# A change to a kernel

A Trainium2 kernel in raw Bass. Each change is traced through the code before it is run; then its result is given, and at the end why.

## The inputs

From the reference program:

~~~python
D_MODEL = 1024
BATCH = 1
SEQ = 256
DEPTH = 2
HEAD_DIM = 64
N_SB_HEADS = 12
SB_WIDTH = N_SB_HEADS * HEAD_DIM
N_MEM_HEADS = 4
MEM_WIDTH = N_MEM_HEADS * HEAD_DIM
MEM_TOKENS = 256
MIX_WIDTH = SB_WIDTH + MEM_WIDTH
POOL_WINDOWS = (2, 4, 8, 16)
N_POOL_GROUPS = len(POOL_WINDOWS)
POOL_WIDTH = SB_WIDTH
POOL_GROUP = POOL_WIDTH // N_POOL_GROUPS
D_FF = -(-8 * D_MODEL // (3 * 256)) * 256
SB_BLOCK = 128
N_A_LAYERS = DEPTH // 2
N_B_LAYERS = DEPTH - N_A_LAYERS
EPS = 1e-6
DEPTH_2 = 1
N_HEADS_A = 8
N_IDX_HEADS = 8
IDX_DIM = 32
TOPK_TOKENS = 256
N_HEADS_B = 8
N_KV_GROUPS_B = 2
HEADS_PER_GROUP = N_HEADS_B // N_KV_GROUPS_B
CMP_BLOCK = 32
CMP_STRIDE = 16
CMP_HIDDEN = 128
SLC_BLOCK = 64
N_SLC_BLOCKS = 16
WINDOW = 512
FORCED_SCORE = 1.0e4
N_BUCKETS = 32
MAX_DISTANCE = 128
D_FF_2 = 4 * D_MODEL
Q_BLOCK_A = 128
Q_BLOCK_B = 64
W_QA = N_HEADS_A * HEAD_DIM
W_KA = HEAD_DIM
W_VA = HEAD_DIM
W_QI = N_IDX_HEADS * IDX_DIM
W_KI = IDX_DIM
W_WI = N_IDX_HEADS
def setup_inputs(seed=0):
    out = dict(first_inputs(seed))
    for name, value in second_inputs(seed + 1).items():
        if name != "x":
            out[name + "_2"] = value
    return out
def setup_inputs(seed=0):
    import zlib
    import numpy as np
    out = dict(_drawn_inputs(seed))
    spreads = {}
    factors = {'mem_norm': 8.0,
     'kv_norm': 2.841,
     'b_norm_mix': 4.897,
     'norm_mix_2': 3.283,
     'cmp_pe_k_2': 8.0,
     'cmp_pe_v_2': 3.078,
     'norm_mlp_2': 3.141,
     'norm_final_2': 2.727}
    for name, (base, spread) in spreads.items():
        noise = np.random.default_rng([zlib.crc32(name.encode()), seed]).standard_normal(out[name].shape)
        drawn = base * np.exp(spread * noise) if base else spread * noise
        out[name] = __import__('jax').numpy.asarray(drawn.astype(out[name].dtype))
    for name, factor in factors.items():
        out[name] = (out[name] * factor).astype(out[name].dtype)
    return out
~~~

## The kernel

This version passes the check below. Parts that the changes do not touch are left out, as marked.

~~~python
import math
from contextlib import ExitStack
import numpy as np
import concourse.bass as bass
from concourse import mybir
S = 256
D = 1024
P = 128
KC = D // P
FF1 = 2816
FF2 = 4096
SB = 768
# ... lines 13 to 26 left out
JOBS = [("in", 4, 2, "dve"), ("mem_a", 2, 1, "act"), ("mem_b", 2, 1, "act"), ("a_out", 4, 2, "dve"),
        ("a_gu", 22, 11, "dve"), ("a_down", 11, 2, "dve"), ("kv", 6, 3, "act"), ("q", 4, 2, "dve"),
        ("b_out", 4, 2, "dve"), ("b_gu", 22, 11, "dve"), ("b_down", 11, 2, "dve"), ("front", 6, 3, "act"),
        ("cmp_k", 1, 0, ""), ("front_rest", 1, 1, "act"), ("cmp_v", 1, 0, ""), ("front_a", 2, 1, "act"),
        ("gates", 8, 4, "act"), ("branch_b", 2, 2, "dve"),
        ("branch_a", 2, 2, "dve"), ("out2", 4, 2, "dve"), ("up2", 16, 8, "dve"), ("down2", 16, 2, "dve")]
U0, G0, EMPTIED_BY, PAIR = {}, {}, [], []
# ... lines 34 to 49 left out
def emptied(g, engine):
    return EMPTIED_BY[:g + 1].count(engine)
# ... lines 52 to 61 left out
def build(nc, A):
    fp32, f32r, i32 = mybir.dt.float32, mybir.dt.float32r, mybir.dt.int32
    ACT, ALU, AX = mybir.ActivationFunctionType, mybir.AluOpType, mybir.AxisListType
    ctx = ExitStack()
    with ctx:
# ... lines 67 to 146 left out
        ps = ctx.enter_context(nc.psum_tensor("ps", [P, 8, 512], fp32))
# ... lines 148 to 152 left out
        s_gact, s_gdve = sem("groups_emptied_act"), sem("groups_emptied_dve")
# ... lines 154 to 166 left out
        s_qk, s_qkc = sem("qk_transposed"), sem("qk_copied")
        s_lg, s_m, s_e, s_p = sem("logits"), sem("row_max"), sem("exps"), sem("probs")
# ... lines 169 to 178 left out
        s_clr = sem("cmp_logits_read")
        s_uarg, s_tanh = sem("gelu_arg"), sem("gelu_tanh")
        s_clg, s_clm, s_cex, s_cp, s_cpt, s_cptc = (sem(n) for n in ("cmp_logits", "cmp_shifted", "cmp_exps",
            "cmp_probs", "cmp_probsT", "cmp_probsT_copied"))
        s_gb, s_ix, s_rl, s_ac = (sem(n) for n in ("head_gates", "index_products", "index_relu",
# ... lines 184 to 207 left out
        def bank(b, lo=0, hi=512):
            return ps[:, b, lo:hi]
        def both(t, cols, lo, n=512):
# ... lines 211 to 234 left out
        cmx, csum, crec = (tiny[:, 32 + 16 * n:48 + 16 * n] for n in range(3))
        gb = tiny[:, 80:128]
# ... lines 237 to 254 left out
        pc_v = pc[:, :].rearrange("p (h n) -> p h n", h=16)[:, :, 0:15]
# ... lines 256 to 278 left out
        def _(sp):
# ... lines 280 to 327 left out
            for j in range(2):
                load(U0["front_a"] + j, 0, A["front"][j * P:(j + 1) * P, :])
# ... lines 330 to 341 left out
        def _(pool):
# ... lines 343 to 396 left out
            pool.wait_ge(s_gact, emptied(G0["front"] + 1, "act"))
            copied(X_KC, C_KC + HD, -HD, HD)
            copied(X_VC, C_VC + HD, -HD, HD)
            pool.wait_ge(s_gact, emptied(G0["front"] + 2, "act"))
# ... lines 401 to 403 left out
            pool.wait_ge(s_gact, emptied(G0["front_rest"], "act"))
            copied(X_KW, C_KW + HD, -HD, HD)
            pool.wait_ge(s_sel, 1)
            for h in range(8):
                if h == 6:
                    pool.wait_ge(s_m, A0["nsa"] + 16)
                for T, (lo, hi) in enumerate(CAUSAL):
                    b0 = 384 * h + TABLE_J0 + 128 * T
                    ins = nc.gpsimd.tensor_tensor(sel_strip(h, lo, hi), strip[:, b0:b0 - (hi - lo):-1], sel[:, lo:hi],
                                                  ALU.add)
# ... lines 414 to 418 left out
        def _(act):
# ... lines 420 to 422 left out
            def link(ins):
                chain[0] += 1
                ins.then_inc(s_act, 1)
                act.wait_ge(s_act, chain[0])
# ... lines 427 to 452 left out
            def enter_norm(norm, prev, set_, dsts, following, rows_first=False, squares_first=False):
# ... lines 454 to 459 left out
                act.wait_ge(s_gdve, emptied(G0[prev], "dve"))
# ... lines 461 to 464 left out
                act.wait_ge(s_gdve, emptied(G0[prev] + 1, "dve"))
# ... lines 466 to 492 left out
            def empty_group(g, view, norm, func=ACT.Copy, hi=512):
# ... lines 494 to 496 left out
                ins.then_inc(s_gact, 1)
# ... lines 498 to 539 left out
            def q_copy(k, dst, b, scale):
                act.wait_ge(s_qk, k)
                A_(dst, bank(b), ACT.Copy, scale=scale).then_inc(s_qkc, 1)
# ... lines 543 to 569 left out
            def corrections(job, counted, bs, b_of):
                if not isinstance(b_of, int) or b_of >= 2:
                    act.wait_ge(s_gdve, emptied(G0[job] - 1, "dve") + b_of - 1)
# ... lines 573 to 631 left out
            def sb_softplus(p):
                if p == 0:
                    for e in range(2):
                        act.wait_ge(s_abs, e + 1)
                        v = sb_half(sbE, 0, e)
                        link(A_(v, v, ACT.Exp))
# ... lines 638 to 718 left out
            split_hi(U0["front_a"])
# ... lines 720 to 725 left out
            split_hi(U0["front_a"] + 1)
            act.wait_ge(s_gact, emptied(G0["front_rest"], "act"))
            A_(gb.rearrange("p (t n) -> p t n", t=2), both(front, W_FRONT, C_GB, 24), ACT.Exp, scale=-1.0)\
# ... lines 729 to 743 left out
            front_block("front_a", 0, U0["front_a"] + 2, 0)
            q_copy(11, ch(TT, 14, 2), 7, 1.0)
            act.wait_ge(s_clm, 1)
            A_(pc_v, pc_v, ACT.Exp).then_inc(s_cex, 1)
# ... lines 748 to 751 left out
            n, a0 = len(CAUSAL_PAIRS), A0["nsa"]
            for p in range(n + 3):
                if p >= 4 and p % 2 == 0:
                    for end in ends_of(p - 4):
                        pair_hi(end, s_pv, a0 + 2 * p - 4)
                if 2 <= p < n + 2:
                    act.wait_ge(s_pv, a0 + 2 * p - 6)
                    for e in range(2):
                        act.wait_ge(s_pt, a0 + 2 * p - 3 + e)
# ... lines 761 to 763 left out
                if p < n:
                    for e in range(2):
                        a = a0 + 2 * p + e
# ... lines 767 to 782 left out
            act.wait_ge(s_gact, emptied(G0["gates"] + 3, "act"))
# ... lines 784 to 831 left out
        def _(dve):
            V = nc.vector
            chain = [0]
            def link(ins):
                chain[0] += 1
                ins.then_inc(s_dve, 1)
                dve.wait_ge(s_dve, chain[0])
# ... lines 839 to 848 left out
            def inverse_rms(name, tile=None):
# ... lines 850 to 852 left out
                link(V.scalar_tensor_tensor(v, ssq[:, 0:2][:, at], EPS, ssq[:, 2:4][:, at], ALU.add, ALU.add))
                link(V.tensor_scalar(y.bitcast(i32), v.bitcast(i32), -0.5, float(0x5F3759DF), ALU.mult, ALU.add))
                link(V.scalar_tensor_tensor(g, v, -0.5, y, ALU.mult, ALU.mult))
                for step in range(3):
                    link(V.tensor_tensor(e, g, y, ALU.mult))
                    ins = V.scalar_tensor_tensor(y, e, 1.5, y, ALU.add, ALU.mult)
                    if step < 2:
                        ins.then_inc(s_dve, 1)
                        chain[0] += 1
                        link(V.scalar_tensor_tensor(g, e, 1.5, g, ALU.add, ALU.mult))
# ... lines 863 to 881 left out
            def add_to_x(name, units, nb):
                half_done(name, nb, units)
                if name in ("a_down", "b_down"):
                    for T in range(2):
                        v = tok(x_sb, D, T)[:, 512 * nb:512 * nb + 512]
                        ins = V.scalar_tensor_tensor(v, bank(2 * PAIR[G0[name] + nb] + T), rst[name[0] + "_ffn"][:, T:T + 1], v,
                                                     ALU.mult, ALU.add)
# ... lines 889 to 891 left out
                V.tensor_tensor(v, v, pair_banks(PAIR[G0[name] + nb]), ALU.add).then_inc(s_gdve, 1)
# ... lines 893 to 921 left out
            def mem_max(stage, h):
                dve.wait_ge(s_lg, A0[stage] + h + 1)
                V.tensor_reduce(m_max[h], bank(MEM_L[h // 2] + h % 2).rearrange("p (t n) -> p t n", t=2),
                                AX.X, ALU.max, negate=True).then_inc(s_m, 1)
            def mem_norm(stage, h):
                dve.wait_ge(s_e, A0[stage] + h + 1)
                link(V.reciprocal(m_rec[h], m_sum[h]))
# ... lines 929 to 939 left out
            link(V.memset(cw[:, 60:80], 0.0))
            dve.wait_ge(s_idn, 2)
            V.tensor_tensor(stack, ident[0:60, 0:30], ident[0:60, 30:60], ALU.add).then_inc(s_stk, 1)
# ... lines 943 to 985 left out
            dve.wait_ge(s_gdve, emptied(G0["in"] + 1, "dve"))
            dve.wait_ge(s_blank, N_BLANK)
            def window_sum(dst, src, c0, w):
                link(V.tensor_tensor(dst[:, c0:, w - 1:], src[:, c0:, w - 1:], src[:, c0:, w // 2 - 1:S + PAD - w // 2],
                                     ALU.add))
# ... lines 991 to 1042 left out
            def gated_dve(name, done, norm):
                def body(bs, i, entry=False):
# ... lines 1045 to 1054 left out
                    V.tensor_tensor(slices(t), quad_banks(bs % 2, 0, S), slices(c_), ALU.add).then_inc(s_gdve, 1)
                    dve.wait_ge(s_gdve, emptied(G0[name] - 1, "dve") + b_of + 1)
# ... lines 1057 to 1109 left out
            def sb_plus(p, heads=(0, 1)):
                for e in heads:
# ... lines 1112 to 1114 left out
                    V.scalar_tensor_tensor(sb_half(sbL, p, e), bank(SB_BANK[p % 3] + e, 0, 384), 0.0,
                                           sb_half(sbE, p, e), ALU.max, ALU.add).then_inc(s_sbl, 1)
# ... lines 1117 to 1164 left out
            link(inverse_rms("mix2"))
# ... lines 1166 to 1169 left out
            def x2_assemble(n):
                dve.wait_ge(s_x2t, n + 1)
                for par in range(2):
                    for g in range(2):
# ... lines 1174 to 1180 left out
                        ins = V.tensor_tensor(dst, src, pe_, ALU.add)
# ... lines 1182 to 1186 left out
            x2_assemble(0)
            x2_assemble(1)
            x2_lo(0)
            split_lo(U0["front_rest"], n=8 * 192)
            x2_lo(1)
            split_lo(U0["cmp_v"])
            dve.wait_ge(s_gact, emptied(G0["front"] + 2, "act"))
            V.tensor_scalar(wi.rearrange("p (t n) -> p t n", t=2), both(front, W_FRONT, C_WI, 8), (8 * 32) ** -0.5, None,
                            ALU.mult).then_inc(s_wi, 1)
            split_lo(U0["front_a"])
            def index_sum(h):
                dve.wait_ge(s_rl, h + 1)
                dve.wait_ge(*((s_ac, h) if h else (s_wi, 1)))
                for T, (lo, hi) in enumerate(CAUSAL):
                    r = pt[:, 512 * (h % 2) + lo:512 * (h % 2) + hi]
                    s_ = sc[:, lo:hi]
                    w = wi[:, 8 * T + h:8 * T + h + 1]
                    if h == 0:
                        ins = V.tensor_scalar(s_, r, w, None, ALU.mult)
                    else:
                        ins = V.scalar_tensor_tensor(s_, r, w, s_, ALU.mult, ALU.add)
                ins.then_inc(s_ac, 1)
            index_sum(0)
            index_sum(1)
            index_sum(2)
            index_sum(3)
            split_lo(U0["front_a"] + 1)
            dve.wait_ge(s_gbe, 1)
            link(V.tensor_scalar(gb, gb, -NEG, 1.0, ALU.min, ALU.add))
            V.reciprocal(gb, gb).then_inc(s_gb, 1)
            dve.wait_ge(s_hid, 1)
            link(V.tensor_copy(ga1, bank(7, 0, 60)))
            link(V.tensor_tensor(ga2, ga1, ga1, ALU.mult))
            link(V.tensor_scalar(ga2, ga2, 0.044715, 1.0, ALU.mult, ALU.add))
            link(V.tensor_tensor(ga2, ga2, ga1, ALU.mult))
            V.tensor_scalar(ga2, ga2, float(np.sqrt(2.0 / np.pi)), -40.0, ALU.mult, ALU.max).then_inc(s_uarg, 1)
            index_sum(4)
            index_sum(5)
            dve.wait_ge(s_tanh, 1)
            link(V.tensor_scalar(gth, gth, 1.0, None, ALU.add))
            link(V.reciprocal(gth, gth))
            V.tensor_tensor(gel, gth, ga1, ALU.mult).then_inc(s_gel, 1)
            index_sum(6)
            index_sum(7)
            n, a0 = len(CAUSAL_PAIRS), A0["nsa"]
            replaced = 0
            def top_found():
                if replaced:
                    dve.wait_ge(s_dve, replaced)
                for T, (lo, hi) in enumerate(CAUSAL):
                    ins = V.max(top8[:, 8 * T:8 * T + 8], sc[:, lo:hi])
                return marked(ins)
            def top_taken(found):
                dve.wait_ge(s_dve, found)
                for T, (lo, hi) in enumerate(CAUSAL):
                    ins = V.match_replace(sc[:, lo:hi], top8[:, 8 * T:8 * T + 8], sc[:, lo:hi], TAKEN)
                return marked(ins)
            dve.wait_ge(s_strip, 32)
            dve.wait_ge(s_ac, 8)
            for T, (lo, hi) in enumerate(CAUSAL):
                ins = V.tensor_tensor(sc[:, lo:hi], sc[:, lo:hi], caus[:, 256 * T:256 * T + hi - lo], ALU.add)
            ins.then_inc(s_cau, 1)
            split_lo(U0["gates"])
            split_lo(U0["gates"] + 1)
            dve.wait_ge(s_clg, 1)
            for T in range(2):
                for odd in range(2):
                    v = pc[:, 256 * T:256 * T + 256].rearrange("p (h z n) -> p h z n", h=4, z=2)[:, :, odd, 0:15]
                    at = (8 + odd) * 384 + 224 + 128 * T
                    b_ = strip[:, at:at + 1]
                    b_ = bass.AP(b_.tensor, b_.offset, [b_.ap[0], [768, 4], [-16, 15]])
                    src = bank(5 + odd, 60 * T, 60 * T + 60).rearrange("p (h n) -> p h n", h=4)
                    ins = V.tensor_tensor(v, src, b_, ALU.add)
            ins.then_inc(s_clr, 1)
            dve.wait_ge(s_clr, 1)
            def per_row(t):
                return bass.AP(t.tensor, t.offset, [t.ap[0], [1, 16], [0, 15]])
            link(V.tensor_reduce(cmx, pc_v, AX.X, ALU.max))
            link(V.tensor_scalar(cmx, cmx, -1.0e20, None, ALU.max))
            V.tensor_tensor(pc_v, pc_v, per_row(cmx), ALU.subtract).then_inc(s_clm, 1)
# ... lines 1267 to 1281 stand in the diff
                    for end in ends:
                        pair_lo(end, his=ends[-1][0] + 1)
                if p < n:
                    u = CAUSAL_PAIRS[p]
                    for e in range(2):
                        a = a0 + 2 * p + e
                        if p >= 2:
# ... lines 1289 to 1303 stand in the diff
                        replaced = top_taken(found)
                if p == 1:
                    split_lo(U0["gates"] + 2)
                if p in GATE_SPLIT_LO:
                    split_lo(U0["gates"] + GATE_SPLIT_LO[p])
                if p < n:
                    inverted = []
                    for e in range(2):
                        dve.wait_ge(s_e, a0 + 2 * p + e + 1)
                        inverted.append(marked(V.reciprocal(rrec[e], rsum[e])))
                    for e in range(2):
                        dve.wait_ge(s_dve, inverted[e])
                        for T, (lo, hi) in enumerate(CAUSAL):
                            v, r = prob_of(p, e, lo, hi), rrec[e][:, T:T + 1]
                            if u["gate"] is None:
                                ins = V.tensor_scalar(v, v, r, None, ALU.mult)
                            else:
                                g = 24 * T + u["gate"] + e
                                ins = V.tensor_scalar(v, v, r, gb[:, g:g + 1], ALU.mult, ALU.mult)
                        ins.then_inc(s_p, 1)
                if p in TOP_STEPS:
                    replaced = top_taken(found)
                if p == max(TOP_STEPS):
                    dve.wait_ge(s_dve, replaced)
                    V.tensor_scalar(sel[:, 0:384], sc[:, 0:384], TAKEN, NEG, ALU.not_equal, ALU.mult).then_inc(s_sel, 1)
            gv = gates[:, :].rearrange("p (t n) -> p t n", t=2)
            split_lo(U0["branch_a"])
            split_lo(U0["branch_a"] + 1)
            dve.wait_ge(s_mm, U0["branch_b"] + 2)
            dve.wait_ge(s_sig, 1)
            for nb in range(2):
                v = gv[:, :, D + 512 * nb:D + 512 * nb + 512]
                V.tensor_tensor(v, v, pair_banks(PAIR[G0["branch_b"] + nb]), ALU.mult).then_inc(s_gdve, 1)
            split_lo(U0["out2"])
            dve.wait_ge(s_sig, 2)
            for nb in range(2):
                half_done("branch_a", nb, 2)
                va = gv[:, :, 512 * nb:512 * nb + 512]
                vb = gv[:, :, D + 512 * nb:D + 512 * nb + 512]
                V.tensor_tensor(va, va, pair_banks(PAIR[G0["branch_a"] + nb]), ALU.mult).then_inc(s_gdve, 1)
                dve.wait_ge(s_gdve, emptied(G0["branch_a"] + nb, "dve"))
                V.tensor_tensor(va, va, vb, ALU.add).then_inc(s_mx, 1)
                if nb:
                    split_lo(U0["out2"] + 1)
                transposed_lo(SET["branches"], [(None, a_hi, a_lo)], (2 * nb, 2 * nb + 1))
            rest("out2", 4)
            enter_norm("mlp2", "out2", 4, "mlp2", [(GCOL["norm_mlp_2"], a_hi, a_lo)], "up2")
            dve.wait_ge(s_rst, NORM["mlp2"] + 1)
            link(V.tensor_tensor(rms2, rst["mlp2"], rst["mlp2"], ALU.mult))
            def up2(bs, i, qs=(0, 1)):
                b_of = bs + 2 * i
                for q in qs:
                    split_lo(U0["up2"] + 2 * bs + 2 + q, i)
                dve.wait_ge(s_cor, 22 + b_of + 1)
                if not isinstance(b_of, int) or b_of >= 2:
                    dve.wait_ge(s_hhi, 22 + b_of - 1)
                t = slot(mlp_a, bs % 2)
                V.tensor_tensor(slices(t), quad_banks(bs % 2, 0, S), slices(slot(mlp_b, bs % 2)), ALU.add).then_inc(s_gdve, 1)
                dve.wait_ge(s_gdve, emptied(G0["up2"] - 1, "dve") + b_of + 1)
                V.scalar_tensor_tensor(t, t, 0.0, t, ALU.max, ALU.mult).then_inc(s_gh, 1)
                dve.wait_ge(s_hhi, 22 + b_of + 1)
                cols = bass.ds(1024 * bs + 2048 * i, 1024)
                V.tensor_tensor(h_lo[:, cols], t, h_hi[:, cols].bitcast(fp32), ALU.subtract).then_inc(s_hlo, 1)
            up2(0, 0, (1, 2))
            up2(1, 0, (1,))
            with dve.Fori(0, 2) as i:
                up2(2, i)
                up2(3, i)
            up2(6, 0)
            up2(7, 0)
            rest("down2", 16)
            dve.wait_ge(s_gfin, 32)
            def last_add(T, n):
                dve.wait_ge(s_last, 2 * T + n + 1)
                lo, hi = LAST_COLUMNS[T][n]
                src = bank(4, 0, 256)
                if n < 2:
                    hi, src = lo + 512, bank(2 * PAIR[G0["down2"] + n] + T)
                else:
                    dve.wait_ge(s_xadd, 2 * T + n)
                v = tok(x_sb, D, T)[:, lo:hi]
                V.scalar_tensor_tensor(v, src, rms2[:, T:T + 1], v, ALU.mult, ALU.add).then_inc(s_xadd, 1)
# ... lines 1386 to 1390 left out
            def last_mean(T):
                n = len(LAST_COLUMNS[T]) - 1
                dve.wait_ge(s_ssq, NORM["final2"] + 2 * T + n)
                if T:
                    V.scalar_tensor_tensor(var[:, 1:2], last_sum(1, 0), EPS, last_sum(1, 1), ALU.add, ALU.add)\
                        .then_inc(s_mean, 1)
                else:
                    V.tensor_scalar(var[:, 0:1], last_sum(0, 0), EPS, None, ALU.add).then_inc(s_mean, 1)
            def last_rows(T):
# ... lines 1400 to 1403 left out
                link(V.tensor_scalar(e, last_sum(T, n), var[:, T:T + 1], -0.5, ALU.add, ALU.mult))
                dve.wait_ge(s_root, T + 1)
                link(V.reciprocal(g, g))
                link(V.scalar_tensor_tensor(e, e, g, g, ALU.mult, ALU.mult))
                V.scalar_tensor_tensor(y, e, 1.5, g, ALU.add, ALU.mult).then_inc(s_rst, 1)
# ... lines 1409 to 1422 left out
        def _(pe):
# ... lines 1424 to 1427 left out
            def pair_free(g, q):
                before = [h for h in range(g) if q in PAIRS[h]]
                if before:
                    e = EMPTIED_BY[before[-1]]
                    pe.wait_ge(s_gact if e == "act" else s_gdve, emptied(before[-1], e))
# ... lines 1433 to 1532 left out
            def normed(set_):
                seen = set()
                def need(c):
                    if c // 2 not in seen:
                        seen.add(c // 2)
# ... lines 1538 to 1547 left out
            def x_flips(prev, nb):
                def call():
                    pe.wait_ge(s_gdve, emptied(G0[prev] + nb, "dve"))
# ... lines 1551 to 1651 left out
            def mem_logits(stage, p, qT, mkT):
                for T in range(2):
                    for e in range(2):
# ... lines 1655 to 1657 left out
                        if T:
                            ins.then_inc(s_lg, 1)
# ... lines 1660 to 1686 left out
            pe.wait_ge(s_gact, emptied(G0["mem_a"], "act"))
            two_chunks(5, mem_keys(0))
            memory_piece(1)
            pe.wait_ge(s_qkc, 1)
# ... lines 1691 to 1764 left out
            def blocks_loop(name, bs, i):
# ... lines 1766 to 1768 left out
                else:
                    pe.wait_ge(s_gdve, emptied(G0[name] - 1, "dve") + b_of - 1)
# ... lines 1771 to 1793 left out
            def b_round(r):
                pe.wait_ge(s_gact, emptied(G0["kv"] + 1, "act"))
# ... lines 1796 to 1808 left out
            def query_rows():
                pe.wait_ge(s_qkc, 2)
# ... lines 1811 to 1885 left out
            pe.wait_ge(s_qkc, 5)
            pe.wait_ge(s_neg, 1)
            pe.wait_ge(s_idr, 1)
            pe.wait_ge(s_gdve, emptied(G0["q"], "dve"))
# ... lines 1890 to 1903 left out
            for p in range(5):
                sb_sums(p)
                if p == 1:
                    pe.wait_ge(s_gdve, emptied(G0["q"] + 1, "dve"))
# ... lines 1908 to 1945 left out
            def cmp_flips():
                pe.wait_ge(s_gact, emptied(G0["front"] + 1, "act"))
# ... lines 1948 to 1974 left out
            def index_products(four):
                if four:
                    pe.wait_ge(s_rl, 4)
                    pe.wait_ge(s_gact, emptied(G0["front_rest"], "act"))
                else:
                    pe.wait_ge(s_gact, emptied(G0["front"] + 2, "act"))
# ... lines 1981 to 1994 left out
            def index_inputs():
                pe.wait_ge(s_gact, emptied(G0["front"] + 2, "act"))
# ... lines 1997 to 2005 left out
                    MM(ps[32 * q:32 * q + 32, 7, 0:30], w2[:, 32 * (q % 2):32 * (q % 2) + 32], gel[:, 0:30],
                       start=True, stop=True)
                for g in range(2):
                    for q in range(4):
                        ins = MM(ps[32 * q:32 * q + 32, 7, P + HD * g:P + HD * g + HD], cw[:, 30 + 15 * g:62 + 15 * g],
                                 w2[:, HD:2 * HD], start=True, stop=True)
                ins.then_inc(s_cmpp, 1)
            def q_head(slot0, h, T):
                return TT[64 * (h % 2):64 * (h % 2) + 64, S * (slot0 + h // 2) + P * T:S * (slot0 + h // 2) + P * T + P]
            def cmp_logits():
                pe.wait_ge(s_cmpc, 1)
                pe.wait_ge(s_qkc, 9)
                for T in range(2):
                    for h in range(8):
                        c0 = 60 * T + 15 * (h // 2)
                        r = slice(64 * (h % 2), 64 * (h % 2) + 64)
                        ins = MM(bank(5 + h % 2, c0, c0 + 15), q_head(4, h, T),
                                 kcmpT[r, 15 * (h // 4):15 * (h // 4) + 15], start=True, stop=True)
                ins.then_inc(s_clg, 1)
            def cmp_transposes():
                pe.wait_ge(s_cp, 1)
                pe.wait_ge(s_qkc, 12)
                for hh in range(2):
                    for T in range(2):
                        ins = nc.tensor.transpose(bank(6, S * hh + P * T, S * hh + P * T + P),
                                                  pc[:, S * T + P * hh:S * T + P * hh + P], ident[:, :])
                ins.then_inc(s_cpt, 1)
            def front_a_piece(n):
                us, g = U0["front_a"] + n // 4, G0["front_a"]
                if n == 0:
                    group_free(g)
                if n % 4 == 0:
                    pe.wait_ge(s_lo, us + 1)
                ins = mult_pieces(us, [(n, 2 * PAIR[g], 512, 512 * (n % 4))], AH, 0, KC - 1)
                if n % 4 == 3:
                    ins.then_inc(s_mm, 1)
            def gate_piece(n):
                u, k = n // 4, n % 4
                us, g = U0["gates"] + u, G0["gates"] + u // 2
                if n % 8 == 0:
                    group_free(g)
                if k == 0:
                    pe.wait_ge(s_lo, us + 1)
                ins = mult_pieces(us, [(4 * (u % 2) + k, 2 * PAIR[g], 512, 512 * k)], AH, 0, KC - 1)
                if k == 3:
                    ins.then_inc(s_mm, 1)
            for b in range(3):
                group_free(G0["front"] + b)
                for q in range(2):
                    block_unit(U0["front"] + 2 * b + q, 0, q, G0["front"] + b, AH,
                               before={(0, 0): {2: x_flips("b_down", 1)}, (2, 0): {2: cmp_flips, 3: cmp_flips_exchanged}}.get((b, q)),
                               need=normed("mix2") if b == 0 else None)
            cmp_products(0)
            group_free(G0["front_rest"])
            block_unit(U0["front_rest"], 0, 0, G0["front_rest"], AH, wd=192, nk=8, before={4: index_inputs})
            pe.wait_ge(s_x2p, 2)
            pe.wait_ge(s_qkc, 7)
            index_products(0)
            cmp_products(1)
            pe.wait_ge(s_rl, 1)
            front_a_piece(0)
            front_a_piece(1)
            cmp_hidden()
            index_products(1)
            front_a_piece(2)
            pe.wait_ge(s_rl, 5)
            queries(6, C_QB)
            front_a_piece(3)
            front_a_piece(4)
            pe.wait_ge(s_rl, 6)
            queries(5, C_QB + 256)
            cmp_kv()
            front_a_piece(5)
            pe.wait_ge(s_rl, 8)
            keys(4, C_KS, X_KS, 5)
            front_a_piece(6)
            cmp_logits()
            front_a_piece(7)
            keys(7, C_KW, X_KW, 6)
            pe.wait_ge(s_idr, 1)
# ... lines 2086 to 2092 stand in the diff
                    return MM(logits_of(p, e, T), q_head(u["q"], u["head"] + e, T),
                              TT[64 * e:64 * e + 64, k0:k0 + P * (T + 1)], start=True, stop=True)
                if p % 2 == 0:
                    product(0, 1).then_inc(s_lb, 1)
                    product(1, 0)
                    product(1, 1).then_inc(s_lg, 1)
                    product(0, 0).then_inc(s_lg, 1)
                else:
                    product(0, 0)
                    product(1, 0)
                    product(0, 1).then_inc(s_lg, 1)
                    pe.wait_ge(s_lb, p // 2 + 1)
                    product(1, 1).then_inc(s_lg, 1)
            def pair_transposes(p):
                pe.wait_ge(s_ptc, a0 + 2 * p - 4)
                for e in range(2):
                    pe.wait_ge(s_p, a0 + 2 * p + e + 1)
                    for c in range(3):
                        ins = nc.tensor.transpose(bank(TB + e, P * c, P * c + P), prob_of(p, e, P * c, P * c + P),
                                                  ident[:, :])
                    ins.then_inc(s_pt, 1)
            def pair_values(p):
                u = CAUSAL_PAIRS[p]
                o, v = u["out"], [tok(front, W_FRONT, T)[:, u["v"]:u["v"] + HD] for T in range(2)]
                pe.wait_ge(s_ptc, a0 + 2 * p - 2)
                if p % 2 == 0:
                    pe.wait_ge(s_olo, o)
                outs = [out_of(o)[64 * e:64 * e + 64] for e in range(2)]
                if u["cmp"]:
                    for e in range(2):
                        h = u["head"] + e
                        q0 = 32 * (h % 4)
                        MM(outs[e], vcmp[q0:q0 + 15, HD * (h // 4):HD * (h // 4) + HD],
                           pct[q0:q0 + 15, S * (h // 4):S * (h // 4) + S], start=True, stop=False)
                for e in range(2):
                    MM(outs[e], v[0], probT_of(p, e)[:, 0:S], start=u["first"] and not u["cmp"], stop=False)
                for e in range(2):
# ... lines 2130 to 2143 stand in the diff
            queries(7, C_QA + 256)
            gate_piece(5)
            cmp_transposes()
            gate_piece(6)
            gate_piece(7)
            pair_logits(2)
            pair_logits(3)
            pe.wait_ge(s_cptc, 1)
            pe.wait_ge(s_qkc, 13)
            for p in range(0, n, 2):
                pair_transposes(p)
                gate_piece(8 + 2 * p)
                pair_transposes(p + 1)
                for k in range(3):
                    gate_piece(9 + 2 * p + k)
                pair_values(p)
                pair_values(p + 1)
                if p + 4 < n:
                    pair_logits(p + 4)
                    pair_logits(p + 5)
            pe.wait_ge(s_olo, O0["dsa"])
            pe.wait_ge(s_m, a0 + 2 * n)
            wide_job("branch_b", 2, MH, c0=4)
            pe.wait_ge(s_olo, O0["dsa"] + 4)
            def mix_flips(nb):
                def call():
                    pe.wait_ge(s_mx, nb + 1)
                    flips(lambda T: tok(gates, 2 * D, T), (2 * nb, 2 * nb + 1))
                return call
            def a_columns(j, nb, ks=(0, 1)):
                return mult_pieces(U0["branch_a"] + j, [(2 * j + k, 2 * PAIR[G0["branch_a"] + nb], 512, D * k + 512 * nb)
                                                        for k in ks], MH, 0, 3)
            group_free(G0["branch_a"])
            pe.wait_ge(s_lo, U0["branch_a"] + 1)
            a_columns(0, 0)
            pe.wait_ge(s_lo, U0["branch_a"] + 2)
            a_columns(1, 0).then_inc(s_half, 1)
            group_free(G0["branch_a"] + 1)
            a_columns(0, 1).then_inc(s_mm, 1)
            a_columns(1, 1, (0,))
            mix_flips(0)()
            a_columns(1, 1, (1,)).then_inc(s_mm, 1)
            wide_job("out2", 4, AH, before={0: {3: mix_flips(1)}}, need=normed("branches"), inside=x_flips("out2", 0))
            first_block("up2", "mlp2", "out2")
            blocks_loop("up2", 1, 0)
            with pe.Fori(0, 3) as i:
                blocks_loop("up2", 2, i)
                blocks_loop("up2", 3, i)
            wide_job("down2", 16, HH, need=lambda c: pe.wait_ge(s_hlo, 22 + c // 4 + 1), by_tile=True)
def distance_buckets():
    n = np.arange(512 - TABLE_J0)
    large = 16 + (np.log(np.maximum(n, 1).astype(np.float32) / np.float32(16)) / np.float32(math.log(128 / 16)) * np.float32(16)).astype(np.int32)
    of = np.where(n < 16, n, np.minimum(large, 31))
    return [(int(np.flatnonzero(of == k)[0]), int(np.flatnonzero(of == k)[-1]) + 1) for k in range(32)]
BUCKETS = distance_buckets()
FIRST_PARTS = (0, 1024, 512, 1536)
B_ROUNDS = [("k", 0), ("k", 2), ("k", 4), ("m", 0)]
SB_BANK = (6, 0, 4)
MEM_L = (6, 4)
MEM_OUT = {0: 6, 1: 4, 8: 6, 9: 4}
CAUSAL = ((0, 128), (128, 384))
LAST_ROWS = (((0, 640), (640, 1024)), ((0, 384), (384, 704), (704, 1024)))
LAST_COLUMNS = (((0, 512), (512, 1024)), ((0, 512), (512, 768), (768, 1024)))
GROUP_PARTS = ((slice(0, P), 0, 0), (slice(0, 64), 1, 2 * P), (slice(64, P), 1, 3 * P + 64), (slice(0, P), 2, 5 * P + 64))
GROUP_BLOCKS = (((0, 0), (1, 2 * P)), ((0, P), (1, 3 * P), (2, 5 * P)), ((1, 4 * P), (2, 6 * P)))
def units_of(o0, chunk0, heads):
    out = []
    for h, branches in enumerate(heads):
        for n, b in enumerate(branches):
            end = h % 2 == 1 and n == len(branches) - 1
            out.append({"bias": None, "sel": False, "gate": None, "cmp": False, "head": h, "first": n == 0,
                        "last": n == len(branches) - 1, "pair": (o0 + h // 2, h % 2 == 0 and n == 0),
                        "end": (o0 + h // 2, chunk0 + h // 2) if end else None, **b})
    return out
CAUSAL_PAIRS = []
for _h in range(0, 8, 2):
    _out = O0["nsa"] + _h // 2
    CAUSAL_PAIRS += [
        {"head": _h, "bias": 8 + _h, "gate": 8 + _h, "sel": False, "cmp": True, "q": 4,
         "k": (12 + _h // 4, 13 - _h // 4),
# ... lines 2224 to 2310 left out
~~~

## The check

Each version is built for the chip and then run in the instruction-level simulator with its race detector on. The run must end, and the outputs must be finite and agree with the reference within bounds. A version can fail by a data race, a semaphore race, a deadlock, NaN or inf, wrong values, a read of memory that it has not written, or a refusal by the build. The simulator fills memory that was never written with NaN and refuses most reads of bytes that still belong to an earlier tile.

## Change 1, to the kernel above

~~~diff
--- before.py
+++ after.py
@@ -1267,15 +1267,14 @@
             dve.wait_ge(s_cau, 1)
             for _k in range(TOPS_AHEAD):
                 replaced = top_taken(top_found())
-            def cmp_norm():
-                dve.wait_ge(s_cex, 1)
-                link(V.tensor_reduce(csum, pc_v, AX.X, ALU.add))
-                link(V.tensor_scalar(csum, csum, 1.0e-30, None, ALU.max))
-                link(V.reciprocal(crec, csum))
-                dve.wait_ge(s_gb, 1)
-                link(V.tensor_tensor(crec.rearrange("p (t n) -> p t n", t=2), crec.rearrange("p (t n) -> p t n", t=2),
-                                     gb.rearrange("p (t n) -> p t n", t=2)[:, :, 0:8], ALU.mult))
-                V.tensor_tensor(pc_v, pc_v, per_row(crec), ALU.mult).then_inc(s_cp, 1)
+            dve.wait_ge(s_cex, 1)
+            link(V.tensor_reduce(csum, pc_v, AX.X, ALU.add))
+            link(V.tensor_scalar(csum, csum, 1.0e-30, None, ALU.max))
+            link(V.reciprocal(crec, csum))
+            dve.wait_ge(s_gb, 1)
+            link(V.tensor_tensor(crec.rearrange("p (t n) -> p t n", t=2), crec.rearrange("p (t n) -> p t n", t=2),
+                                 gb.rearrange("p (t n) -> p t n", t=2)[:, :, 0:8], ALU.mult))
+            V.tensor_tensor(pc_v, pc_v, per_row(crec), ALU.mult).then_inc(s_cp, 1)
             for p in range(n + 3):
                 if p >= 4 and p % 2 == 0:
                     ends = ends_of(p - 4)
@@ -1289,15 +1288,13 @@
                             dve.wait_ge(s_pt, a - 3)
                         if u["sel"]:
                             dve.wait_ge(s_selb, u["bias"] + e + 1)
-                        dve.wait_ge(s_lg, a0 + 2 * (p if p < 2 else p | 1) + 2)
+                        dve.wait_ge(s_lg, a0 + 2 * (p | 1) + 2)
                         for T, (lo, hi) in enumerate(CAUSAL):
                             b0 = 384 * (u["bias"] + e) + TABLE_J0 + 128 * T
                             b_ = sel_strip(u["bias"] + e, lo, hi) if u["sel"] else strip[:, b0:b0 - (hi - lo):-1]
                             ins = V.tensor_tensor_reduce(prob_of(p, e, lo, hi), logits_of(p, e, T), b_, -1.0, -NEG,
                                                          ALU.add, ALU.min, nmax[e][:, T:T + 1])
                         ins.then_inc(s_m, 1)
-                if p == 0:
-                    cmp_norm()
                 for k in range(TOP_STEPS.get(p, 0)):
                     found = top_found()
                     if k + 1 < TOP_STEPS[p]:
@@ -2086,7 +2083,7 @@
             n, a0 = len(CAUSAL_PAIRS), A0["nsa"]
             def pair_logits(p):
                 u = CAUSAL_PAIRS[p]
-                if p < 2 or p % 2 == 0:
+                if p % 2 == 0:
                     pe.wait_ge(s_m, a0 + 2 * p)
                 def product(e, T):
                     k0 = S * u["k"][e]
@@ -2130,14 +2127,13 @@
                     MM(outs[e][:, P:S], v[1], probT_of(p, e)[:, S:S + P], start=False, stop=u["last"])\
                         .then_inc(s_pv, 1)
             gate_piece(0)
-            pe.wait_ge(s_clr, 1)
-            pe.wait_ge(s_qkc, 10)
-            pe.wait_ge(s_gact, emptied(G0["front_a"], "act"))
-            pair_logits(0)
             gate_piece(1)
             gate_piece(2)
+            pe.wait_ge(s_clr, 1)
+            pe.wait_ge(s_gact, emptied(G0["front_a"], "act"))
             queries(6, C_QA)
             pe.wait_ge(s_qkc, 11)
+            pair_logits(0)
             pair_logits(1)
             gate_piece(3)
             gate_piece(4)
~~~

### Trace

1. The hunks, in order.
- DVE, hunk 1: `cmp_norm` loses its `def` and runs inline before `for p in range(n + 3)`. It touches `csum`, `crec`, `gb`, `pc_v`, `s_cex`, `s_gb`, `s_cp` and the `s_dve` chain.
- DVE, hunk 2: the `s_lg` threshold becomes `a0 + 2 * (p | 1) + 2` for every p, and the call at p == 0 goes.
- PE, hunk 3: `pair_logits` waits on `s_m` only for even p, so p = 1 loses `s_m >= a0 + 2`.
- PE, hunk 4: `pair_logits(0)` moves behind `queries(6, C_QA)` and the `s_qkc` 11 wait. `gate_piece(1)` and `gate_piece(2)` move ahead of the `s_clr` and `s_gact` waits. The `s_qkc` 10 wait is removed.

2. Hunk 1, names and writers. `per_row` is defined just above. `pc_v` gets its sum from DVE (`s_clr`), its shift (`s_clm`), and ACT's `A_(pc_v, pc_v, ACT.Exp).then_inc(s_cex, 1)`. The inlined text still opens with `dve.wait_ge(s_cex, 1)`. `gb` is finished by `V.reciprocal(gb, gb).then_inc(s_gb, 1)`, and `dve.wait_ge(s_gb, 1)` is kept. `csum` is `tiny` 48:64, `crec` 64:80, `gb` 80:128: disjoint. The only printed call of `cmp_norm` is the removed one. All reads have writers.

3. Hunk 1, same-engine ordering. The Trainium skill's Vector engine page warns that a same-engine read-after-write needs a semaphore. `csum` to `csum` to `crec` to the product with `gb` each go through `link`, which waits for its own count. The final product reads `crec` after the last link and signals `s_cp`. The block just before ends in `top_taken`, which returns `marked(ins)`, a count on the same chain; the next link waits for a higher count from the same FIFO engine. In the loop, at p = 0, `top_found` waits `s_dve` for `replaced`, an earlier number that the links have already passed. No count is reused or skipped.

4. Can DVE now wait for ever on `s_cex`? Formerly DVE had already signalled `s_m` for pair 0 before that wait. ACT reaches the exp after `front_block("front_a", ...)`, `q_copy(11, ..., 7, 1.0)` and `s_clm`. Copy 11 drains bank 7, that is `keys(7, C_KW, X_KW, 6)`, issued by PE before `gate_piece(0)`. The counts agree: `cmp_logits` wants 9, `keys(4)` is 10, `keys(7)` is 11, `queries(6, C_QA)` is 12 (wanted before bank 6 is overwritten in `cmp_transposes`), `queries(7, C_QA + 256)` is 13. `s_clm` is signalled by DVE before the inlined block. ACT's pair loop, where pair maxima are used, stands after the exp in the printed order. So `s_cex` needs nothing that DVE does later.

5. The rest of that cycle. PE's gate pieces 0 to 3 need `s_lo` for `U0["gates"] + 1`, and 4 to 7 the next unit; `split_lo(U0["gates"])` and `split_lo(U0["gates"] + 1)` are issued by DVE before its `s_clg` wait. PE then waits `s_clr` 1 (DVE, before `s_clm`) and the emptying of `front_a` by ACT, which stands before copy 11. `s_qkc` 11 follows. Then `pair_logits(0)` waits `s_m >= a0`, the total of earlier stages. Each of these is met without pair 0's maximum.

6. Hunks 2 and 3 together, counted by hand. Each `pair_logits` increments `s_lg` twice. After p = 0 it is a0 + 2, after p = 1 a0 + 4. DVE at p = 0 now wants 2 * 1 + 2 = 4, so a0 + 4; at p = 1 a0 + 4 too; at p = 2 and 3 a0 + 8, as in the old text. The last couple, p = n - 2 and n - 1, wants a0 + 2n, which n pairs deliver.
Does PE at p = 1 still depend on DVE? If it kept `s_m >= a0 + 2` while DVE wanted a0 + 4, the two would deadlock. The changed `if p % 2 == 0:` removes precisely that wait. Between p = 0 and p = 1 PE has nothing to wait for from DVE; `s_lb >= 1` at p = 1 comes from PE's own `product(0, 1)` of p = 0. The cycle does not exist.

7. PSUM banks under hunk 3. Without the `s_m` wait, can PE write pair 1's logits into a bank while DVE reads pair 0's? The PSUM page says a TensorE write and a VectorE read on one bank and quadrant raise an error at any address. The definition of `logits_of` is left out. The order closes it anyway: DVE reads nothing of pair 0 until `s_lg` is a0 + 4, after pair 1's last product. Matmuls complete in program order by the TensorE page, so the count means all eight products landed. The next writers, `pair_logits(2)`, wait `s_m >= a0 + 4`, both pairs read. Pair 1's regions being separate from pair 0's is what couples (2, 3) onward already require: odd p had no `s_m` wait there, and DVE read both afterwards.

8. Hunk 4, pair 0's inputs. It reads Q chunk 4 (`"q": 4`, head 0) and K chunks 12 and 13. The old wait was `s_qkc` 10; `s_qkc` 11 implies it. `s_clr` and the `front_a` emptying still precede pair 0. Could copy 12 overwrite its operands? Chunks 12 and 13 are read again for h = 2 to 6, after copy 12 in both versions, and Q chunks from 4 up serve all `nsa` heads, so copy 12's chunks must lie elsewhere.

9. Hunk 4, `queries(6, C_QA)`. It reads `front_a` output and writes bank 6. Bank 6 held the odd-head compressed logits; `s_clr` still precedes it, and so does the `front_a` wait. Does pair 0 share bank 6? In the old order the queries followed pair 0 with no wait on its reads, so a shared bank would already have collided; now they come earlier still.

10. Hunk 4, gate pieces 1 and 2. They write the same banks `2 * PAIR[G0["gates"]]` as piece 0, which was already ahead of the `s_clr` wait and whose `group_free` precedes all three. Their `s_lo` wait is taken at k == 0. Nothing they read belongs to the waits they now pass.

11. Downstream. PE's `cmp_transposes` waits `s_cp` 1, now signalled earlier, and `s_qkc` 12. ACT lines 748 to 751 are left out; whatever they need of `s_cp`, DVE gives it before its first `s_e` wait, as before. DVE's p = 0 step then waits for exps of pair 0, whose `s_m` was signalled in the same step. The inlined product writes `pc` after `s_cex`, and `cmp_transposes` reads it only after `s_cp`.

12. Weighing. No fault was met. The riskiest new access is pair 1's logits written without waiting for DVE's reads of pair 0; it is closed by `dve.wait_ge(s_lg, a0 + 2 * (p | 1) + 2)`. The riskiest wait, `s_cex` before pair 0, is fed only by earlier work. The forecast is a pass, with a small remainder for the left-out ACT lines.

Verdict before the run: it passes the check (chance of passing: 94 in 100).

### Result

The version passed the check. It also gave the right result on a Trainium2 chip.

## Why change 1 passed

A near version failed with a data race:

~~~text
PsumBankConflict: PSUM bank conflict (core 0): PE WRITE(ps) and the earlier DVE READ(ps) both use PSUM bank 6, partitions 0-31, and nothing orders them: the earlier instruction is DVE instruction #516 and engine PE is only synchronized with DVE instructions through #511.
Prior Instruction I-2776 : DVE TensorTensor out=[dt.float32@pc_69_set+288:[[512, 128], [64, 4], [1, 15]]] in=[dt.float32@ps_set+3132:[[4096, 128], [1, 60]], dt.float32@strip_102_set+3808:[[6144, 128], [768, 4], [-16, 15]]] op=AluOpType.add  update:S[cmp_logits_read]++1
[cut]
~~~

From that version to this one:

~~~diff
--- before.py
+++ after.py
@@ -2130,7 +2130,7 @@
             gate_piece(1)
             gate_piece(2)
+            pe.wait_ge(s_clr, 1)
             pe.wait_ge(s_gact, emptied(G0["front_a"], "act"))
             queries(6, C_QA)
-            pe.wait_ge(s_clr, 1)
             pe.wait_ge(s_qkc, 11)
             pair_logits(0)
~~~

The place most easily broken is PSUM bank 6. DVE reads the compressed logits through `src = bank(5 + odd, 60 * T, 60 * T + 60)` and signals `ins.then_inc(s_clr, 1)` on the last of those reads. PE then writes bank 6 again with `queries(6, C_QA)`. In this version `pe.wait_ge(s_clr, 1)` stands before that call.

The near version differs only in having that wait after the call. Its message names bank 6, PE's write, and DVE instruction #516, the add that updates `cmp_logits_read`, which is `s_clr`; PE was synchronized with DVE only through #511. The remaining wait on `s_gact` does not cover that read. The rule comes from the message and from the PSUM page: two engines on one bank and quadrant must be ordered, whatever the addresses.

The coupled logits hold by two matching edits. PE drops its `s_m` wait for p = 1, and DVE's `dve.wait_ge(s_lg, a0 + 2 * (p | 1) + 2)` wants a0 + 4 at p = 0, so both pairs' products land before DVE reads either. The inlined block cannot stall: `s_cex` depends on copy 11 and `s_clm`, neither of which needs pair 0's maximum.

The trace in hindsight. The forecast was right. Steps 4 to 6 decided the deadlock question and step 7 the logits banks; step 9 named the wait that the near version shows to be necessary, "`s_clr` still precedes it". Step 8's reason, "Chunks 12 and 13 are read again for h = 2 to 6", is true. The printed entry has `"k": (12 + _h // 4, 13 - _h // 4)`, and its `_h` runs over 0, 2, 4, 6, so 0 and 2 give 12 and 13, while 4 and 6 give 13 and 12: every one of them reads both chunks. Where copy 12 lands, in step 8, and pair 1's separate regions, in step 7, rest on left-out lines, `logits_of` among them; the pass settles them for the checker, and the chip run gave the right result.

To carry over. When a matmul into a reused PSUM bank is moved relative to its waits, check that the wait on the other engine's last read of that bank still precedes it. When one side's wait is dropped to issue two products together, check that the reader waits for both.
